# A change to a kernel

A Trainium2 kernel in Tile. Each change is traced through the code before it is run; then its result is given, and at the end why.

## The inputs

From the reference program:

~~~python
D_MODEL = 1024
BATCH = 1
SEQ = 1024
DEPTH = 1
GRID_W = 64
CTX_LEN = 256
N_HEADS = 16
N_KV_HEADS = 4
HEAD_DIM = 64
KV_REP = N_HEADS // N_KV_HEADS
ATTN_W = N_HEADS * HEAD_DIM
KV_W = N_KV_HEADS * HEAD_DIM
Q_BLOCK = 128
ROPE_THETA = 10000.0
ROPE_AXIS_DIM = HEAD_DIM // 2
D_SSM = D_MODEL // 2
SSM_GROUP = 16
N_SSM_GROUPS = D_SSM // SSM_GROUP
SSM_STATE = 64
DT_MIN = 1e-3
DT_MAX = 1e-1
D_FF = 4 * D_MODEL
NORM_EPS = 1e-6
OFF_Q = 0
OFF_K = OFF_Q + ATTN_W
OFF_V = OFF_K + KV_W
OFF_U = OFF_V + KV_W
OFF_GA = OFF_U + D_SSM
OFF_GS = OFF_GA + D_MODEL
W_IN_COLS = OFF_GS + D_MODEL
kernel_name = 'hybrid_s5_gqa_gated_dit_block'
~~~

The reference program's inputs, by name, type and shape:

~~~text
x: float32 [1, 1024, 1024]
c: float32 [1, 1024]
ctx: float32 [1, 256, 1024]
c_ctx: float32 [1024]
w_mod: float32 [1, 1024, 6144]
b_mod: float32 [1, 6144]
norm1_g: float32 [1, 1024]
norm2_g: float32 [1, 1024]
w_in: float32 [1, 1024, 4096]
q_norm_g: float32 [1, 64]
k_norm_g: float32 [1, 64]
ssm_lambda_re: float32 [1, 2, 32, 64]
ssm_lambda_im: float32 [1, 2, 32, 64]
ssm_log_dt: float32 [1, 2, 32]
ssm_b_re: float32 [1, 2, 32, 64, 16]
ssm_b_im: float32 [1, 2, 32, 64, 16]
ssm_c_re: float32 [1, 2, 32, 16, 64]
ssm_c_im: float32 [1, 2, 32, 16, 64]
ssm_d: float32 [1, 512]
w_glu: float32 [1, 512, 512]
b_glu: float32 [1, 512]
w_br_attn: float32 [1, 1024, 1024]
w_br_ssm: float32 [1, 512, 1024]
w_out: float32 [1, 1024, 1024]
w_mlp1: float32 [1, 1024, 4096]
b_mlp1: float32 [1, 4096]
w_mlp2: float32 [1, 4096, 1024]
b_mlp2: float32 [1, 1024]
~~~

## The kernel

This version passes the check below. Parts that the changes do not touch are left out, as marked.

~~~python
from contextlib import ExitStack
import numpy as np
import concourse.bass as bass
import concourse.tile as tile
from concourse import mybir
from concourse._compat import with_exitstack
F32 = mybir.dt.float32
F32R = mybir.dt.float32r
I32 = mybir.dt.int32
AF = mybir.ActivationFunctionType
OP = mybir.AluOpType
AX = mybir.AxisListType
PSUM = bass.MemoryType.PSUM
DRAM = bass.MemoryType.DRAM
D = 1024
SEQ = 1024
CTX = 256
NH, NKV, HD = 16, 4, 64
DSSM = 512
NG, PS, GH = 32, 64, 16
DFF = 4096
EPS = 1e-6
GRID_W = 64
def rope_tables():
    half = 16
    inv = (np.float32(10000.0) ** (-np.arange(half, dtype=np.float32) / np.float32(half))).astype(np.float32)
    tok = np.arange(SEQ)
    row = (tok // GRID_W).astype(np.float32)
    col = (tok % GRID_W).astype(np.float32)
    cos = np.zeros((SEQ, 64), np.float32)
    sin = np.zeros((SEQ, 64), np.float32)
    for a, pos in enumerate((row, col)):
        ang = (pos[:, None] * inv).astype(np.float32)
        for h in range(2):
            sl = slice(a * 32 + h * 16, a * 32 + h * 16 + 16)
            cos[:, sl] = np.cos(ang)
            sin[:, sl] = np.sin(ang) * (-1.0 if h == 0 else 1.0)
    t = np.stack([cos, sin]).astype(np.float32).reshape(2, 128, 8, 64)
    return np.ascontiguousarray(t)
@with_exitstack
def block_kernel(ctx, tc, io, out, dbg=None):
    nc = tc.nc
    V, S, G, T = nc.vector, nc.scalar, nc.gpsimd, nc.tensor
    LD = nc.sync
    def pool(name, **kw):
        p = tc.tile_pool(name=name, bufs=1, **kw)
        return p
    def dump(name, ap):
        if dbg is not None:
            dbg(nc, name, ap)
    def rows(ap, r):
        while len(ap.shape) > 1:
            ap = ap[0]
        return ap.rearrange("(k p) -> k p", p=r)
    def bcast_rows(ap, n, parts=128):
        while len(ap.shape) > 1:
            ap = ap[0]
        return bass.AP(tensor=ap.tensor, offset=ap.offset, ap=[[0, parts], [1, n]])
    cst = ctx.enter_context(pool("cst"))
    wp = ctx.enter_context(pool("wp"))
    dr = ctx.enter_context(pool("dr", space=DRAM))
    ident = cst.tile([128, 128], F32, name="ident")
    V.memset(ident, 1.0)
    G.affine_select(ident, ident, pattern=[[1, 128]], compare_op=OP.is_equal, fill=0.0, base=0,
                    channel_multiplier=-1)
    w_in = io["w_in"][0]
    w_mod = io["w_mod"][0]
    R_C, R_B, R_G1, R_G2, R_B1, R_GLU = 0, 16, 64, 72, 80, 112
    NR = 116
    cnt = {"n": 0}
    def wload(src, shape):
        raw = wp.tile([128, 1024], F32, name="wr", tag="wr", bufs=3)
        LD.dma_start(raw[:, :int(np.prod(shape))].rearrange("p (a b) -> p a b", a=shape[0]), src)
        return raw
    def wtile(src, shape, scale_row=None, low=None, raw=None):
        n = int(np.prod(shape))
        if raw is None:
            raw = wload(src, shape)
        H = wp.tile([128, 1024], F32R, name="wH", tag="wH", bufs=4)
        L = wp.tile([128, 1024], F32R, name="wL", tag="wL", bufs=4)
        if scale_row is not None:
            sr = scale_row if shape[0] == 1 else scale_row[:, None, :].to_broadcast([128, shape[0], shape[1]])
            rr = raw[:, :n] if shape[0] == 1 else raw[:, :n].rearrange("p (a b) -> p a b", a=shape[0])
            V.tensor_tensor(rr, rr, sr, op=OP.mult)
        S.activation(H[:, :n], raw[:, :n], AF.Copy)
        (low or G).tensor_tensor(L[:, :n], raw[:, :n], H[:, :n], op=OP.subtract)
        return H, L
    def mm3(ps, pairs):
        n = len(pairs)
        for i, (lH, lL, rH, rL) in enumerate(pairs):
            T.matmul(ps, lH, rH, start=i == 0, stop=False)
            T.matmul(ps, lH, rL, start=False, stop=False)
            T.matmul(ps, lL, rH, start=False, stop=i == n - 1)
    def rsqrt(y, v, tmp):
        V.tensor_scalar(y.bitcast(I32), v.bitcast(I32), -0.5, 1597463007.0, op0=OP.mult, op1=OP.add)
        for _ in range(3):
            V.tensor_tensor(tmp, y, y, op=OP.mult)
            V.scalar_tensor_tensor(tmp, tmp, -0.5, v, op0=OP.mult, op1=OP.mult)
            V.scalar_tensor_tensor(y, tmp, 1.5, y, op0=OP.add, op1=OP.mult)
    hp_ = pool("hp", reuse_waits="tile")
    hpool = hp_.__enter__()
    sq_ = pool("sq", side="right", reuse_waits="tile")
    sq = sq_.__enter__()
    psA_ = pool("psA", space=PSUM, reuse_waits="tile")
    psA = psA_.__enter__()
    def mmb():
        return psA.tile([128, 512], F32, name="mm", tag="mm", bufs=3)
    def six():
        cnt["n"] ^= 1
        return mmb() if cnt["n"] else psA.tile([128, 512], F32, name="s", tag="s", bufs=3)
    def trb():
        return psA.tile([128, 512], F32, name="tr", tag="tr", bufs=2)
    hH = {}
    hL = {}
    def h_tiles(p, f):
        n = 512 if f < 2 else 256
        for k in range(8):
            hH[f, k] = p.tile([128, n], F32R, name=f"hH{f}{k}")
            hL[f, k] = p.tile([128, n], F32R, name=f"hL{f}{k}")
    h_tiles(hpool, 0)
    def h_l(t, k):
        f, i = (t // 4, t % 4) if t < 8 else (2, t - 8)
        return hH[f, k][:, i * 128:(i + 1) * 128], hL[f, k][:, i * 128:(i + 1) * 128]
    def chunk(c0, mid=None):
        ws = []
        for kp in range(4):
            if kp == 3 and mid:
                mid()
            src = w_in[kp * 256:(kp + 1) * 256, c0:c0 + 512].rearrange("(a p) n -> p a n", p=128)
            ws.append(wtile(src, (2, 512)))
        return ws
    def units(ws, ts, n=512, wide=False):
        pss = [(six() if wide else mmb()) for _ in ts]
        per = 8 // len(ws)
        w = 1024 // per
        for k in range(8):
            wH, wL = ws[k // per]
            o = slice((k % per) * w, (k % per) * w + n)
            for ps, t in zip([ps[:, :n] for ps in pss], ts):
                lH, lL = h_l(t, k)
                T.matmul(ps, lH, wH[:, o], start=k == 0, stop=False)
                T.matmul(ps, lL, wH[:, o], start=False, stop=False)
                T.matmul(ps, lH, wL[:, o], start=False, stop=k == 7)
        return pss
    a0_ = pool("a0", reuse_waits="tile")
    ptp = a0_.__enter__()
    pm_ = pool("pm", side="right", reuse_waits="tile")
    pm = pm_.__enter__()
    st_ = pool("st", side="right", reuse_waits="tile")
    st = st_.__enter__()
    rw = pm.tile([128, 128], F32, name="rw")
    x_in = io["x"][0].rearrange("(c t) d -> t c d", t=8)
    c_in = io["ctx"][0].rearrange("(c t) d -> t c d", t=8)
    NC_ = 32
    def pp(name, shape=(128, NC_), dt=F32, p=None):
        return (p or sq).tile(list(shape), dt, name=name)
    xt = {}
    def load_x(t, p, tag, bufs):
        x = p.tile([128, 1024], F32, name=tag, tag=tag, bufs=bufs)
        if t < 8:
            LD.dma_start(x, x_in[t])
        else:
            j = t - 8
            for q in range(4):
                LD.dma_start(x[32 * q:32 * q + 32], c_in[4 * j + q])
        xt[t] = x
    prow = pp("prow", (32, 3, 128), p=pm)
    ldt = pp("ldt", (32, 2), p=pm)
    dprow = pp("dprow", (16, 32), p=pm)
    load_x(0, ptp, "x0", 4)
    LD.dma_start(rw[R_C:R_C + 8], rows(io["c"], 128))
    LD.dma_start(rw[R_C + 8:R_C + 16], rows(io["c_ctx"], 128))
    LD.dma_start(rw[R_B:R_B + 48], rows(io["b_mod"], 128))
    LD.dma_start(rw[R_G1:R_G1 + 8], rows(io["norm1_g"], 128))
    LD.dma_start(rw[R_G2:R_G2 + 8], rows(io["norm2_g"], 128))
    LD.dma_start(rw[R_B1:R_B1 + 32], rows(io["b_mlp1"], 128))
    LD.dma_start(rw[R_GLU:R_GLU + 4], rows(io["b_glu"], 128))
    LD.dma_start(prow[:, 0, :], io["ssm_lambda_re"][0].rearrange("d (q r) p -> (d q) (r p)", r=2))
    LD.dma_start(prow[:, 1, :], io["ssm_lambda_im"][0].rearrange("d (q r) p -> (d q) (r p)", r=2))
    LD.dma_start(ldt, io["ssm_log_dt"][0].rearrange("d (q r) -> (d q) r", r=2))
    LD.dma_start(dprow, rows(io["ssm_d"], 32))
    for t in (1, 2, 3):
        load_x(t, ptp, "x0", 4)
    ssx = cst.tile([128, 10], F32, name="ssx")
    rsx = cst.tile([128, 10], F32, name="rsx")
    tsx = cst.tile([128, 10], F32, name="tsx")
    def tiles_of(f):
        return range(4 * f, 4 * f + 4) if f < 2 else range(8, 10)
    def norm_sq(f):
        for t in tiles_of(f):
            junk = st.tile([128, 1024], F32, name="junk", tag="junk", bufs=1)
            S.activation(junk, xt[t], AF.Square, accum_out=ssx[:, t:t + 1])
    def norm_x(f, sq=True):
        tiles = tiles_of(f)
        a, b = tiles[0], tiles[-1] + 1
        if sq:
            norm_sq(f)
        V.tensor_scalar(ssx[:, a:b], ssx[:, a:b], 1.0 / D, EPS, op0=OP.mult, op1=OP.add)
        rsqrt(rsx[:, a:b], ssx[:, a:b], tsx[:, a:b])
        for t in tiles:
            V.tensor_scalar(xt[t], xt[t], rsx[:, t:t + 1], None, op0=OP.mult)
    norm_sq(0)
    man_ = tc.manual_schedule(engines={mybir.EngineType.PE, mybir.EngineType.DVE})
    man_.__enter__()
    pt = trb()
    T.transpose(pt[:, :NR], rw[:NR], ident[:NR, :NR])
    cols = cst.tile([128, NR], F32, name="cols")
    V.tensor_copy(cols, pt[:, :NR])
    sil = cst.tile([128, 16], F32, name="sil")
    onec = cst.tile([128, 1], F32, name="onec")
    V.memset(onec, 1.0)
    S.activation(sil, pt[:, R_C:R_C + 16], AF.Silu)
    silz = ptp.tile([128, 8, 32], F32, name="silz")
    V.memset(silz, 0.0)
    V.tensor_copy(silz[:, :, 0:2], sil.rearrange("p (w k) -> p k w", w=2))
    def x_tr(f, k):
        p = trb()
        for i, t in enumerate(tiles_of(f)):
            T.transpose(p[:, i * 128:(i + 1) * 128], xt[t][:, k * 128:(k + 1) * 128], ident)
        return p
    def modulate(f, steps=0):
        n = 128 * len(tiles_of(f))
        w = 1 if f == 2 else 0
        for k in range(8):
            p = x_tr(f, k)
            S.activation(hH[f, k], p[:, :n], AF.Identity, bias=shc[:, k, w:w + 1], scale=scc[:, k, w:w + 1])
            hf = st.tile([128, 512], F32, name="hf", tag="hf", bufs=4)
            V.tensor_scalar(hf[:, :n], p[:, :n], scc[:, k, w:w + 1], shc[:, k, w:w + 1], op0=OP.mult, op1=OP.add)
            (V if k % 2 else G).tensor_tensor(hL[f, k], hf[:, :n], hH[f, k], op=OP.subtract)
            later(steps)
    shc = cst.tile([128, 8, 2], F32, name="shc")
    scc = cst.tile([128, 8, 2], F32, name="scc")
    x0T = [ptp.tile([128, 512], F32, name=f"x0T{k}") for k in range(8)]
    m1 = {}
    sel = ptp.tile([128, 4], F32, name="sel")
    iv = ident.rearrange("p (a s m) -> p a s m", a=2, s=2)
    V.tensor_tensor(sel.rearrange("p (s m) -> p s m", s=2), iv[:, 0, :, 0:2], iv[:, 1, :, 0:2], op=OP.add)
    def mod1(q, kk):
        if kk == 0:
            m1[q] = psA.tile([128, 512], F32, name="s", tag="s", bufs=3)
        w = st.tile([128, 1024], F32, name="xt", tag="xt", bufs=4) if kk else \
            wp.tile([128, 1024], F32, name="wr", tag="wr", bufs=3)
        wv = w.rearrange("p (a s n) -> p a s n", a=2, s=2)
        src = w_mod[kk * 256:(kk + 1) * 256, 0:2048].rearrange("(a p) (s n) -> p a s n", p=128, s=2)
        for a in range(2):
            LD.dma_start(wv[:, a], src[:, a, :, q * 256:(q + 1) * 256])
        for a in range(2):
            for sc in range(2):
                j = 32 * (2 * a + sc)
                T.matmul(m1[q][j:j + 32, :256], silz[:, 2 * kk + a, :], wv[:, a, sc, :],
                         start=kk == 0, stop=kk == 3, tile_position=(0, j))
    def mod1_cols(q):
        m1s = ptp.tile([128, 256], F32, name="m1s", tag="m1s", bufs=2)
        S.activation(m1s, m1[q][:, :256], AF.Copy)
        m1t = psA.tile([128, 512], F32, name="s", tag="s", bufs=3)
        for i in range(2):
            T.matmul(m1t[:, i * 4:(i + 1) * 4], m1s[:, i * 128:(i + 1) * 128], sel, start=True, stop=True)
        m1v = m1t[:, :8].rearrange("p (i s m) -> p s i m", i=2, s=2)
        ks = slice(2 * q, 2 * q + 2)
        for sc, dst in enumerate((shc, scc)):
            b0 = R_B + 8 * sc + 2 * q
            V.tensor_tensor(dst[:, ks], m1v[:, sc], cols[:, b0:b0 + 2][:, :, None].to_broadcast([128, 2, 2]),
                            op=OP.add)
        V.scalar_tensor_tensor(scc[:, ks], scc[:, ks], 1.0,
                               cols[:, R_G1 + 2 * q:R_G1 + 2 * q + 2][:, :, None].to_broadcast([128, 2, 2]),
                               op0=OP.add, op1=OP.mult)
        for k in (2 * q, 2 * q + 1):
            S.activation(hH[0, k], x0T[k], AF.Identity, bias=shc[:, k, 0:1], scale=scc[:, k, 0:1])
            V.tensor_scalar(x0T[k], x0T[k], scc[:, k, 0:1], shc[:, k, 0:1], op0=OP.mult, op1=OP.add)
            (G if k % 2 else V).tensor_tensor(hL[0, k], x0T[k], hH[0, k], op=OP.subtract)
    ga_d = dr.tile([8, 128, 1024], F32, name="ga_d")
    gs_d = dr.tile([8, 128, 1024], F32, name="gs_d")
    def gate_load(i):
        c0 = 2048 + 128 * i
        return wtile(w_in[:, c0:c0 + 128].rearrange("(a p) n -> p a n", p=128), (8, 128))
    def gate_half(i, gw, f, o=None):
        wH, wL = gw[i]
        ps = mmb()
        mm3(ps, [(wH[:, k * 128:(k + 1) * 128], wL[:, k * 128:(k + 1) * 128], hH[f, k], hL[f, k]) for k in range(8)])
        o = sp.tile([128, 512], F32, name="go", tag="go", bufs=2) if o is None else o
        S.activation(o, ps, AF.Sigmoid)
        dst = (ga_d if i < 8 else gs_d)[i % 8]
        LD.dma_start(dst[:, f * 512:(f + 1) * 512], o)
    ws_u, acc = [], []
    def w_u(q):
        ws_u.append(wtile(w_in[q * 256:(q + 1) * 256, 1536:2048].rearrange("(a p) n -> p a n", p=128), (2, 512)))
    def u_part(q, t):
        if q == 0:
            acc.append(mmb() if t < 3 else psA.tile([128, 512], F32, name="s", tag="s", bufs=3))
        wH, wL = ws_u[q]
        for k in (2 * q, 2 * q + 1):
            o = slice((k % 2) * 512, (k % 2) * 512 + 512)
            lH, lL = h_l(t, k)
            T.matmul(acc[t], lH, wH[:, o], start=k == 0, stop=False)
            T.matmul(acc[t], lL, wH[:, o], start=False, stop=False)
            T.matmul(acc[t], lH, wL[:, o], start=False, stop=k == 7)
    def x0_tr(k):
        S.activation(x0T[k], x_tr(0, k), AF.Copy)
    class Later:
        def __init__(self, e):
            self.e = e
        def __getattr__(self, nm):
            return lambda *a, **k: put_off.append((getattr(self.e, nm), a, k))
    def later(n):
        for _ in range(min(n, len(put_off))):
            fn, a, k = put_off.pop(0)
            fn(*a, **k)
    put_off = []
    W = Later(V)
    V.tensor_copy(prow[:, 2, :].rearrange("q (r p) -> q r p", r=2), ldt[:, :, None].to_broadcast([32, 2, 64]))
    ptr = trb()
    for i in range(3):
        T.transpose(ptr[:, 32 * i:32 * i + 32], prow[:, i, :], ident[:32, :32])
    T.transpose(ptr[:32, 96:112], dprow, ident[:16, :16])
    lam = pp("lam", (128, 3, NC_), p=pm)
    W.tensor_copy(lam, ptr[:, :96].rearrange("p (a b) -> p a b", a=3))
    dcol = pp("dcol", (32, 16), p=pm)
    W.tensor_copy(dcol, ptr[:32, 96:112])
    lre, lim, ldtc = lam[:, 0, :], lam[:, 1, :], lam[:, 2, :]
    deye = pp("deye", (32, 16, GH))
    e16 = pp("e16", (32, GH), p=pm)
    W.tensor_tensor(e16, ident[:32, 0:16], ident[:32, 16:32], op=OP.add)
    W.tensor_tensor(deye, dcol[:, :, None].to_broadcast([32, 16, GH]), e16[:, None, :].to_broadcast([32, 16, GH]),
                    op=OP.mult)
    MAGIC = 12582912.0
    NA = 11
    tmps = [pp(f"tp{i}", (128, NA, NC_), p=pm) for i in range(4)]
    itmp = pp("itp", (128, 4, NC_), dt=I32, p=pm)
    def vexp(o, x, m):
        xc, n, r, q = [t[:, :m] for t in tmps]
# ... lines 331 to 341 left out
    def vsincos(sn, cs, x):
# ... lines 343 to 354 left out
        W.tensor_tensor(sn, sn, r, op=OP.mult)
        W.tensor_tensor(sn, sn, r, op=OP.add)
        W.tensor_scalar(cs, h2, -1.0 / 3628800.0, None, op0=OP.mult)
        for cf in (1 / 40320.0, -1 / 720.0, 1 / 24.0, -0.5):
            W.scalar_tensor_tensor(cs, cs, cf, h2, op0=OP.add, op1=OP.mult)
        W.tensor_scalar(cs, cs, 1.0, None, op0=OP.add)
        W.tensor_scalar(t, k, 0.25, MAGIC, op0=OP.mult, op1=OP.add)
        W.tensor_scalar(t, t, -MAGIC, None, op0=OP.add)
        W.scalar_tensor_tensor(k, t, -4.0, k, op0=OP.mult, op1=OP.add)
        W.scalar_tensor_tensor(t, k, -1.0, k, op0=OP.mult, op1=OP.max)
        W.tensor_scalar(r, t, -1.0, 1.0, op0=OP.mult, op1=OP.add)
        W.tensor_scalar(t, t, -1.0, 2.0, op0=OP.mult, op1=OP.add)
        W.tensor_tensor(k, k, t, op=OP.mult)
        W.tensor_tensor(h2, cs, k, op=OP.mult)
        W.tensor_tensor(t, sn, k, op=OP.mult)
        W.tensor_tensor(cs, cs, r, op=OP.mult)
        W.tensor_tensor(sn, sn, r, op=OP.mult)
        W.tensor_tensor(cs, cs, t, op=OP.subtract)
        W.tensor_tensor(sn, sn, h2, op=OP.add)
    dt = pp("dt", (128, 1, NC_), p=pm)
    zr = pp("zr", (128, 4, NC_), p=pm)
    zi = pp("zi", (128, NA, NC_), p=pm)
    er = pp("er", (128, 4, NC_), p=pm)
    PRe = pp("PRe", (128, 9, NC_), p=pm)
    PIm = pp("PIm", (128, 9, NC_), p=pm)
    WIm = pp("WIm", (128, NA, NC_))
    WRe = pp("WRe", (128, NA, NC_))
    r8 = pp("r8")
    vexp(dt, ldtc[:, None, :], 1)
    W.tensor_tensor(zr[:, 0], lre, dt[:, 0], op=OP.mult)
    W.tensor_tensor(zi[:, 0], lim, dt[:, 0], op=OP.mult)
    W.tensor_scalar(zr[:, 1:2], zr[:, 0:1], 2.0, None, op0=OP.mult)
    W.tensor_scalar(zr[:, 2:4], zr[:, 0:2], 4.0, None, op0=OP.mult)
    for m, n in ((1, 1), (2, 2), (4, 4), (8, 3)):
        W.tensor_scalar(zi[:, m:m + n], zi[:, 0:n], float(2 ** m), None, op0=OP.mult)
    vexp(er, zr, 4)
    vsincos(WIm, WRe, zi)
    W.memset(PRe[:, 0, :], 1.0)
    W.memset(PIm[:, 0, :], 0.0)
    for i in range(4):
        W.tensor_tensor(PRe[:, 1 << i], er[:, i], WRe[:, i], op=OP.mult)
        W.tensor_tensor(PIm[:, 1 << i], er[:, i], WIm[:, i], op=OP.mult)
    W.tensor_copy(r8, er[:, 3])
    def cmul(E1, E2, oR, oI, aR, aI, bR, bI, t1, t2, t3=None, t4=None):
        t3 = t1 if t3 is None else t3
        t4 = t2 if t4 is None else t4
        E1.tensor_tensor(t1, aR, bR, op=OP.mult)
        E1.tensor_tensor(t2, aI, bI, op=OP.mult)
        E2.tensor_tensor(oR, t1, t2, op=OP.subtract)
        E1.tensor_tensor(t3, aR, bI, op=OP.mult)
        E1.tensor_tensor(t4, aI, bR, op=OP.mult)
        E2.tensor_tensor(oI, t3, t4, op=OP.add)
    for m, n in ((2, 1), (4, 3)):
        br = PRe[:, m:m + 1, :].to_broadcast([128, n, NC_])
        bi = PIm[:, m:m + 1, :].to_broadcast([128, n, NC_])
        cmul(W, W, PRe[:, m + 1:m + n + 1, :], PIm[:, m + 1:m + n + 1, :], PRe[:, 1:n + 1, :], PIm[:, 1:n + 1, :],
             br, bi, tmps[0][:, :n], tmps[1][:, :n])
    later(40)
    norm_x(0, False)
    for kk in range(4):
        mod1(0, kk)
        if kk == 2:
            w_u(0)
    x0_tr(0)
    x0_tr(1)
    u_sb = sq.tile([128, NG, 8, GH], F32, name="u_sb")
    ucT = sq.tile([128, NG, 32], F32, name="ucT")
    mod1_cols(0)
    later(5)
    todo = [(q, kk) for q in range(1, 4) for kk in range(4)]
    def ahead(n):
        for _ in range(min(n, len(todo))):
            q, kk = todo.pop(0)
            mod1(q, kk)
            if kk == 3:
                w_u(q)
    for k in range(2, 8):
        x0_tr(k)
        if k in (3, 5, 6, 7):
            ahead(1)
    for q in range(4):
        for t in range(4):
            u_part(q, t)
            ahead(1)
            later((4, 4, 4, 0)[q])
            if q < 3 and t == 1:
                mod1_cols(q + 1)
    for t in range(4):
        S.activation(u_sb[:, :, t, :], acc[t].rearrange("p (g h) -> p g h", h=GH), AF.Copy)
    for t in (4, 5, 6, 7):
        load_x(t, st, "xt", 4)
    graw = wload(w_in[:, 2048:2176].rearrange("(a p) n -> p a n", p=128), (8, 128))
    gH = ptp.tile([128, 1024], F32R, name="gH")
    gL = ptp.tile([128, 1024], F32R, name="gL")
    S.activation(gH, graw, AF.Copy)
    G.tensor_tensor(gL, graw, gH, op=OP.subtract)
    gate_half(0, {0: (gH, gL)}, 0, st.tile([128, 512], F32, name="hf", tag="hf", bufs=4))
    a0_.__exit__(None, None, None)
    hp1_ = pool("hp1", reuse_waits="tile")
    h_tiles(hp1_.__enter__(), 1)
    hc_ = pool("hc", reuse_waits="tile")
    h_tiles(hc_.__enter__(), 2)
    norm_x(1)
    modulate(1, 4)
    later(len(put_off))
    man_.__exit__(None, None, None)
    for t in (8, 9):
        load_x(t, st, "xt", 4)
    def u_units(ts):
        for ps, t in zip(units(ws_u, ts), ts):
            if t < 8:
                S.activation(u_sb[:, :, t, :], ps.rearrange("p (g h) -> p g h", h=GH), AF.Copy)
            else:
                for q in range(4):
                    S.activation(uc_sb[:, :, 4 * (t - 8) + q, :],
                                 ps[32 * q:32 * q + 32].rearrange("p (g h) -> p g h", h=GH), AF.Copy)
    u_units([4, 5])
    B_in = {}
    for nm in ("re", "im"):
        b = st.tile([128, 512], F32, name="hf", tag="hf", bufs=4).rearrange("p (n h) -> p n h", h=GH)
        src = io["ssm_b_" + nm][0].rearrange("d (q r) p h -> (r p) (d q) h", r=2)
        LD.dma_start(b, src)
        B_in[nm] = b
    PWR = pp("PWR", (128, 2, 10, 16))
    PWI = pp("PWI", (128, 2, 10, 16))
    for pw, src in ((PWR, PRe), (PWI, PIm)):
        V.memset(pw, 0.0)
        G.tensor_copy(pw[:, 0, 0:9, :], src[:, ::-1, 0:16])
        G.tensor_copy(pw[:, 1, 1:10, :], src[:, :, 16:32])
    den, fr, fi, nr = pp("den", p=pm), pp("fr", p=pm), pp("fi", p=pm), pp("nr", p=pm)
    t0 = tmps[0][:, 0]
    V.tensor_tensor(den, lre, lre, op=OP.mult)
    V.tensor_tensor(t0, lim, lim, op=OP.mult)
    V.tensor_tensor(den, den, t0, op=OP.add)
    V.reciprocal(den, den)
    V.tensor_scalar(nr, PRe[:, 1, :], -1.0, None, op0=OP.add)
    ni = PIm[:, 1, :]
    V.tensor_tensor(fr, nr, lre, op=OP.mult)
    V.tensor_tensor(t0, ni, lim, op=OP.mult)
    V.tensor_tensor(fr, fr, t0, op=OP.add)
    V.tensor_tensor(fr, fr, den, op=OP.mult)
    V.tensor_tensor(fi, ni, lre, op=OP.mult)
    V.tensor_tensor(t0, nr, lim, op=OP.mult)
    V.tensor_tensor(fi, fi, t0, op=OP.subtract)
    V.tensor_tensor(fi, fi, den, op=OP.mult)
    BbR = pp("BbR", (128, NC_, GH))
    BbI = pp("BbI", (128, NC_, GH))
    bt1, bt2 = [st.tile([128, 512], F32, name="hf", tag="hf", bufs=4).rearrange("p (n h) -> p n h", h=GH)
                for _ in range(2)]
    sh3 = [128, NC_, GH]
    cmul(V, V, BbR, BbI, B_in["re"], B_in["im"], fr[:, :, None].to_broadcast(sh3), fi[:, :, None].to_broadcast(sh3),
         bt1, bt2)
    dump("PRe", PRe)
    dump("PIm", PIm)
    dump("BbR", BbR)
    dump("BbI", BbI)
    dump("WRe", WRe)
    CT, craws = {}, {}
    for nm in ("re", "im"):
        craw = pm.tile([128, 2, 2, 128], F32, name="craw" + nm)
        src = io["ssm_c_" + nm][0].rearrange("d (o q r) h p -> d o q h r p", o=2, r=2)
# ... lines 516 to 522 left out
    for nm in ("re", "im"):
        p = trb()
        for d in range(2):
            for o in range(2):
                T.transpose(p[:, (2 * d + o) * 128:(2 * d + o) * 128 + 128], craws[nm][:, d, o, :], ident)
        V.tensor_scalar(CT[nm], p.rearrange("p (q h) -> p q h", h=GH), 1.0 if nm == "re" else -1.0, None, op0=OP.mult)
    u_units([6, 7])
    modulate(2)
    st_.__exit__(None, None, None)
    pm_.__exit__(None, None, None)
    sp1_ = pool("sp1", reuse_waits="tile")
    sp1 = sp1_.__enter__()
    NCH = 160
    def col(d, q):
        return d * 16 + q
    Et = {}
    def phasors(q2):
        ER = sp1.tile([128, 2, 2, NCH], F32, name="ER", tag="ER", bufs=2)
        EI = sp1.tile([128, 2, 2, NCH], F32, name="EI", tag="EI", bufs=2)
# ... lines 542 to 544 left out
        for k in range(8):
# ... lines 546 to 550 left out
            t1 = sp1.tile([128, 2, 2, 64], F32, name="et1", tag="et1", bufs=1)
            t2 = sp1.tile([128, 2, 2, 64], F32, name="et2", tag="et2", bufs=1)
            cmul(V, V, ER[:, :, :, m:m + n], EI[:, :, :, m:m + n], ER[:, :, :, 0:n], EI[:, :, :, 0:n], wv[0], wv[1],
                 t1[:, :, :, :n], t2[:, :, :, :n])
    def both(tab, q, n):
        return tab.rearrange("p (d q) h -> p d q h", d=2)[:, :, q:q + 1, :].to_broadcast([128, 2, n, GH])
    def pws(tab, q, i0, n):
        return tab[:, :, i0:i0 + n, q:q + 1].to_broadcast([128, 2, n, GH])
    def pair_params(q):
        X = sp1.tile([128, 2, 2, 8, GH], F32, name="X", tag="X", bufs=1)
        t1 = sp1.tile([128, 2, 8, GH], F32, name="xt1", tag="xt1", bufs=1)
        t2 = sp1.tile([128, 2, 8, GH], F32, name="xt2", tag="xt2", bufs=1)
        cmul(V, V, X[:, 0], X[:, 1], both(BbR, q, 8), both(BbI, q, 8), pws(PWR, q, 1, 8), pws(PWI, q, 1, 8), t1, t2)
        CA = sp1.tile([128, 2, 2, 10, GH], F32, name="CA", tag="CA", bufs=2)
        cr, ci, pr, pi = both(CT["re"], q, 10), both(CT["im"], q, 10), pws(PWR, q, 0, 10), pws(PWI, q, 0, 10)
        t1 = sp1.tile([128, 2, 10, GH], F32, name="ct1", tag="ct1", bufs=1)
        t2 = sp1.tile([128, 2, 10, GH], F32, name="ct2", tag="ct2", bufs=1)
# ... lines 568 to 570 left out
        t1 = sp1.tile([128, 2, 10, GH], F32, name="ct1", tag="ct1", bufs=1)
        t2 = sp1.tile([128, 2, 10, GH], F32, name="ct2", tag="ct2", bufs=1)
# ... lines 573 to 575 left out
        BB = sp1.tile([128, 2, 2, 32], F32, name="BB", tag="BB", bufs=1)
# ... lines 577 to 586 left out
    uc_sb = uc.tile([32, NG, 8, GH], F32, name="uc_sb")
# ... lines 588 to 590 left out
    for g8 in range(0, NG, 16):
        p = trb()
        for i in range(16):
            T.transpose(p[:, i * 32:(i + 1) * 32], uc_sb[:, g8 + i].rearrange("p s h -> p (s h)"),
                        ident[:32, :32])
        V.tensor_copy(ucT[:, g8:g8 + 16, :], p.rearrange("p (g c) -> p g c", c=32))
    uc_.__exit__(None, None, None)
# ... lines 598 to 604 left out
    strip_d = dr.tile([16, 32, 240], F32, name="strip_d")
    def pair_strips(q, X, CA, BB):
        XT = sp.tile([128, 2, 2, 128], F32, name="XT", tag="XT", bufs=1)
        pX = trb()
        for d in range(2):
            for r in range(2):
                T.transpose(pX[:, (2 * d + r) * 128:(2 * d + r + 1) * 128], X[:, r, d].rearrange("p s h -> p (s h)"),
                            ident)
        S.activation(XT.rearrange("p d r c -> p (d r c)"), pX, AF.Copy)
        pS = psA.tile([128, 512], F32, name="s", tag="s", bufs=3)
        for r in range(2):
            T.matmul(pS[:32, 0:128], BB[:, 0, r, :], CA[:, r, 0, 1:9, :], start=r == 0, stop=False)
        for r in range(2):
            T.matmul(pS[:32, 112:128], BB[:, 1, r, :], CA[:, r, 1, 1, :], start=False, stop=False)
        T.matmul(pS[:32, 112:128], ident[:32, :32], deye[:, q, :], start=False, stop=True)
        for r in range(2):
            T.matmul(pS[:32, 128:240], BB[:, 1, r, :], CA[:, r, 1, 2:9, :], start=r == 0, stop=r == 1)
        stp = sp.tile([32, 240], F32, name="stp", tag="stp", bufs=1)
        S.activation(stp, pS[:32, 0:240], AF.Copy)
        LD.dma_start(strip_d[q], stp)
        M0 = sp.tile([128, 2, 128], F32, name="M0", tag="M0", bufs=2)
# ... lines 626 to 630 left out
    def pair_u(q):
        Ug = sp.tile([128, 2, 192], F32, name="Ug", tag="Ug", bufs=2)
        pU = trb()
        for r in range(2):
            T.transpose(pU[:, r * 128:(r + 1) * 128], u_sb[:, 2 * q + r].rearrange("p s h -> p (s h)"), ident)
        S.activation(Ug[:, :, 32:160], pU[:, :256].rearrange("p (r c) -> p r c", r=2), AF.Copy)
        V.tensor_copy(Ug[:, :, 0:32], ucT[:, 2 * q:2 * q + 2, :])
        V.tensor_copy(Ug[:, :, 160:192], ucT[:, 2 * q:2 * q + 2, :])
        return Ug
    def pair_states(q, XT, Ug):
        pr = psA.tile([128, 512], F32, name="s", tag="s", bufs=3)
        pi = psA.tile([128, 512], F32, name="s", tag="s", bufs=3)
# ... lines 643 to 648 left out
        ER, EI = Et[q // 2]
# ... lines 650 to 652 left out
        def rt(name, n=NCH, bufs=1):
            return sp.tile([128, 2, n], F32, name=name, tag=name, bufs=bufs)
        t1, t2, t3, t4 = rt("q1"), rt("q2"), rt("q3"), rt("q4")
        V.tensor_tensor(t1, sr, er_, op=OP.mult)
        V.tensor_tensor(t2, si, ei_, op=OP.mult)
        G.tensor_tensor(t1, t1, t2, op=OP.add)
        V.tensor_tensor(t3, si, er_, op=OP.mult)
        V.tensor_tensor(t4, sr, ei_, op=OP.mult)
# ... lines 661 to 666 left out
        H = sp.tile([128, 2, 2, 128], F32, name="H", tag="H", bufs=2)
# ... lines 668 to 679 left out
    def pair_out(q, CA, M0, Ug, H):
        for r in range(2):
            py = trb() if r else psA.tile([128, 512], F32, name="s", tag="s", bufs=3)
            o = py[:, :128]
            ks = slice(64 * r, 64 * r + 64)
            T.matmul(o, Ug[:, r, 32:160], M0[:, r, :], start=True, stop=False)
            for d in range(2):
                off = 0 if d == 0 else 2
                for c in range(2):
                    hh = H[ks, c, d, :]
                    T.matmul(o, hh, CA[ks, c, d, off:off + 8, :], start=False, stop=(d == 1 and c == 1))
            S.activation(u_sb[:, 2 * q + r].rearrange("p s h -> p (s h)"), o, AF.Copy)
# ... lines 692 to 694 left out
    for q in range(16):
# ... lines 696 to 702 left out
        H = pair_states(q, XT, Ug)
# ... lines 704 to 716 left out
    y2_d = dr.tile([4, 128, 1024], F32, name="y2_d")
# ... lines 718 to 724 left out
    for t in range(8):
        y_ = yp.tile([128, 512], F32, name=f"yld{t}")
        S.activation(y_.rearrange("p (g h) -> p g h", h=GH), u_sb[:, :, 7 - t, :], AF.Gelu_apprx_tanh)
        yld.append(y_)
    for f in range(2):
        yf, gH, gL = [], [], []
        for c in range(4):
            p = trb()
            for t in range(4):
                T.transpose(p[:, t * 128:(t + 1) * 128], yld[4 * f + t][:, c * 128:(c + 1) * 128], ident)
            a = yp.tile([128, 512], F32, name="yf", tag="yf", bufs=4)
            h = yp.tile([128, 512], F32R, name="ygH", tag="ygH", bufs=4)
            l = yp.tile([128, 512], F32R, name="ygL", tag="ygL", bufs=4)
# ... lines 738 to 743 left out
        for c in range(4):
# ... lines 745 to 751 left out
            sg = yp.tile([128, 512], F32, name="sg", tag="sg", bufs=2)
            S.activation(sg, ps, AF.Sigmoid, bias=cols[:, R_GLU + c:R_GLU + c + 1])
            V.tensor_tensor(sg, sg, yf[c], op=OP.mult)
            LD.dma_start(y2_d[c][:, f * 512:(f + 1) * 512], sg)
# ... lines 756 to 759 left out
    NK = 10
    KH, K2 = [None] * 4, [None] * 4
    for h in range(4):
        if h == 3:
            Vt = kvp.tile([128, NK, 256], F32, name="Vt")
        KH[h] = kvp.tile([128, NK * 128], F32R, name=f"KH{h}")
        K2[h] = kvp.tile([65, NK * 128], F32R, name=f"K2{h}")
    def rope_tab(g, src):
        LD.dma_start(g, bcast_rows(io[src], 64))
        cs_ = rp.tile([128, 8, 64], F32, name="cos")
        sn_ = rp.tile([128, 8, 64], F32, name="sin")
# ... lines 771 to 781 left out
    gk = rp.tile([128, 64], F32, name="gk")
    tab = rope_tab(gk, "k_norm_g")
    def norm_rope(us, nh):
        n = nh * 64
        m = nh * len(us)
        vv = rp.tile([128, 16], F32, name="vv", tag="vv", bufs=2)[:, :m]
        yy = rp.tile([128, 16], F32, name="yy", tag="yy", bufs=2)[:, :m]
        tt = rp.tile([128, 16], F32, name="tt", tag="tt", bufs=2)[:, :m]
        for i, (ps, t, o) in enumerate(us):
            sq = rp.tile([128, 512], F32, name="sq", tag="sq", bufs=1)
# ... lines 792 to 797 left out
        for i, (ps, t, o) in enumerate(us):
            qn = rp.tile([128, 512], F32, name="qn", tag="qn", bufs=2)
# ... lines 800 to 807 left out
            t1 = rp.tile([128, 512], F32, name="t1", tag="t1", bufs=1)
# ... lines 809 to 817 left out
    def k_prep(tiles):
        c0 = tiles[0] * 128
        n = 128 * len(tiles)
        for pr_ in range(2):
            p = trb()
            for i, t in enumerate(tiles):
                T.transpose(p[:, i * 128:(i + 1) * 128], ksb[t][:, pr_ * 128:(pr_ + 1) * 128], ident)
            w = slice(c0, c0 + n)
            ha, hb = 2 * pr_, 2 * pr_ + 1
# ... lines 827 to 832 left out
    for ts in ([0, 1], [2], [3], [8], [9], [4, 5], [6, 7]):
        late = ts[0] in (4, 6)
        us = []
        for ps, t in zip(units(ws, ts, 256 if late else 512, True), ts):
            if late:
                ksb[t] = Vt[:, t, :]
            else:
                S.activation(Vt[:, t, :], ps[:, 256:512], AF.Copy)
                ksb[t] = rp.tile([128, 256], F32, name="ksb", tag="ksb", bufs=6)
# ... lines 842 to 849 left out
    for h in range(4):
        S.activation(K2[h][64:65, :], ident[0:1, 0:1].to_broadcast([1, NK * 128]), AF.Copy, scale=-1.0)
    qe_ = pool("qe", side="right", reuse_waits="tile")
    qe = qe_.__enter__()
    rp_ = pool("rq", reuse_waits="tile")
    rp = rp_.__enter__()
    gq = rp.tile([128, 64], F32, name="gq")
    tab = rope_tab(gq, "q_norm_g")
    q_d = dr.tile([8, 128, 1024], F32, name="q_d")
    steps = [(p, f) for p in range(8) for f in range(2)]
    NS = len(steps)
    QQ = {}
    def msb():
        return trb()
    def mxb():
        return psA.tile([128, 512], F32, name="s", tag="s", bufs=3)
    def qprep(s):
        p_, f = steps[s]
        ql = qe.tile([128, 4, 128], F32, name="ql", tag="ql", bufs=2)
        LD.dma_start(ql, q_d[4 * f:4 * f + 4, :, p_ * 128:(p_ + 1) * 128].rearrange("t p c -> p t c"))
        Q1 = qe.tile([128, 2, 512], F32R, name="Q1", tag="Q1", bufs=3)
        Q2 = qe.tile([65, 2, 512], F32R, name="Q2", tag="Q2", bufs=3)
        QQ[s] = (Q1, Q2, qe.tile([128, 8, 3], F32, name="m3", tag="m3", bufs=2))
        yield
        tr = msb()
        for i in range(4):
            T.transpose(tr[:, i * 128:(i + 1) * 128], ql[:, i, :], ident)
        S.activation(Q1[0:64, 0], tr[0:64], AF.Copy)
        S.activation(Q1[64:128, 1], tr[64:128], AF.Copy)
# ... lines 879 to 883 left out
    def maxima(s):
# ... lines 885 to 902 left out
        def fin():
            mm_ = qe.tile([128, 8], F32, name="mm_", tag="mm_", bufs=2)
            V.tensor_reduce(mm_, m3, axis=AX.X, op=OP.max)
            tr = msb()
            T.transpose(tr[:8, :128], mm_, ident)
            mr = qe.tile([8, 128], F32R, name="mr", tag="mr", bufs=2)
            S.activation(mr, tr[:8, :128], AF.Copy)
            LD.dma_start(Q2[64:65].bitcast(F32).rearrange("o j (t c) -> o (j t) c", c=128), mr.bitcast(F32))
        return [mx(t, c) for t in range(4) for c in range(3) if c < 2 or t % 2 == 0], fin
    ROWS = True
    ms = []
    for n in range(2):
        ws = chunk(512 * n)
        for ts in ([0, 1], [2], [3], [4], [5], [6, 7]) if n == 0 else ([0, 1], [2], [3], [4], [5], [6], [7]):
            us = [(ps, t, rp.tile([128, 512], F32, name="qo", tag="qo", bufs=2)) for ps, t in zip(units(ws, ts, wide=n == 0), ts)]
# ... lines 918 to 956 left out
    ones = ap.tile([128, 64], F32, name="ones")
    V.memset(ones, 1.0)
    Ps = [ap.tile([128, 1024], F32, name=f"P{i}") for i in range(6)]
    rl_ = al.tile([128, 512], F32, name="rl")
    lrow_ = al.tile([128, 512], F32, name="lrow")
    pv2 = [al.tile([128, 512], F32, name=f"pvs{i}") for i in range(2)]
    lc2 = [al.tile([128, 8], F32, name=f"lcol{i}") for i in range(2)]
    aD = al.tile([128, 1024], F32, name="aD")
    def mxb():
        return psB.tile([128, 512], F32, name="mx", tag="mx", bufs=3)
    msb = mxb
    l_d = dr.tile([NS, 2, 512], F32, name="l_d")
    PP = {}
    ST = {}
    def scores(s, kt, mid=None):
# ... lines 972 to 974 left out
        sT = psB.tile([128, 1024], F32, name="sT", tag="sT", bufs=2)
# ... lines 976 to 983 left out
        P = Ps[(s * NK + kt) % 6]
        S.activation(P, sT, AF.Exp, scale=HD ** -0.5)
        PP[s, kt] = P
    def values(s, kt):
        kv = steps[s][0] // 2
        if kt == 0:
            pv = psB.tile([128, 512], F32, name="pv", tag="pv", bufs=1)
            accP = ap.tile([128, 1024], F32, name="accP", tag="accP", bufs=2)
            accD = ap.tile([128, 1024], F32, name="accD", tag="accD", bufs=1) if s % 2 == 0 else aD
            ST[s] = (pv, accP, accD)
        pv, accP, accD = ST[s]
        P = PP[s, kt]
# ... lines 996 to 1004 left out
    def take(s):
        pv, accP, accD = ST[s]
        pvs = pv2[s % 2]
        S.activation(pvs, pv, AF.Copy)
        ST[s] = (pvs, accP, accD)
    def add_rows(s, i):
        accP, accD = ST[s][-2:]
        V.tensor_tensor(accD, PP[s, 8] if i == 0 else accD, PP[s, 9] if i == 0 else accP, op=OP.add)
    def sums(s, lp=None):
        pvs, _, accD = ST[s]
        lp = msb() if lp is None else lp
        for j in range(2):
            T.matmul(lp[64 * j:64 * j + 64, :], ones, accD[:, j * 512:(j + 1) * 512], start=True, stop=True)
        lrow = lrow_
        S.activation(lrow, lp, AF.Copy)
        lcol = lc2[s % 2]
        for j in range(2):
            LD.dma_start(lcol[64 * j:64 * j + 64], lrow[64 * j:64 * j + 1, :])
        ST[s] = (pvs, lcol)
    def inverse(s):
        pvs, lcol = ST[s]
        V.reciprocal(lcol, lcol)
        LD.dma_start(l_d[s].rearrange("j (p e) -> (j p) e", e=8), lcol)
        rl = rl_
        for j in range(2):
            LD.dma_start(rl[64 * j:64 * j + 64], bcast_rows(l_d[s][j], 512, 64))
        ST[s] = (pvs, rl)
    def finish(s, E=G):
        p_, f = steps[s]
        pvs, rl = ST[s]
        a_ = ao.tile([128, 512], F32, name=f"at{p_}{f}")
        at[p_, f] = a_
        E.tensor_tensor(a_, pvs, rl, op=OP.mult)
        dump(f"at{p_}{f}", a_)
    m2_d = dr.tile([4, 1, 1024], F32, name="m2_d")
    m2 = {}
    def mod2(i, acc=None, row=None, ps=None):
        sec, k = i // 10, i % 10
        if acc is None:
            if k == 0:
                m2["acc"] = wp.tile([128, 1024], F32, name="wL", tag="wL", bufs=4)
            acc = m2["acc"]
        c = slice((sec + 2) * 1024, (sec + 3) * 1024)
        if k < 8:
            w = wp.tile([128, 1024], F32, name="wr", tag="wr", bufs=3)
            LD.dma_start(w, w_mod[k * 128:(k + 1) * 128, c])
            if k == 0:
                V.tensor_scalar(acc, w, sil[:, k:k + 1], None, op0=OP.mult)
            else:
                V.scalar_tensor_tensor(acc, w, sil[:, k:k + 1], acc, op0=OP.mult, op1=OP.add)
        else:
            h = slice((k - 8) * 512, (k - 7) * 512)
            if k == 8:
                w = wp.tile([128, 1024], F32, name="wr", tag="wr", bufs=3)
# ... lines 1059 to 1066 left out
    def wbr_raw(d):
        return wtile(io["w_br_ssm"][0][:, d * 128:(d + 1) * 128].rearrange("(a p) n -> p a n", p=128), (4, 128))
    def early(i):
# ... lines 1070 to 1072 left out
        elif i < 2:
            tg = ("wH", "wL")[i]
            for cc in range(2):
                y = wp.tile([128, 1024], F32, name=tg, tag=tg, bufs=4)
# ... lines 1077 to 1081 left out
    MK = (4,)
    m2_todo = list(range(10))
    ORDER = {mybir.EngineType.PE, mybir.EngineType.DVE, mybir.EngineType.Activation, mybir.EngineType.Pool}
# ... lines 1085 to 1116 left out
    def split(hi, lo, x, E):
        S.activation(hi, x, AF.Copy)
        E.tensor_tensor(lo, x, hi, op=OP.subtract)
# ... lines 1120 to 1130 left out
    def mmc():
        return psC.tile([128, 512], F32, name="mm", tag="mm", bufs=6)
    def trc():
        return psC.tile([128, 512], F32, name="tr", tag="tr", bufs=2)
    mdp = ctx.enter_context(pool("mdp", side="right", reuse_waits="tile"))
    g2row = mdp.tile([128, 1024], F32, name="g2row")
    sh2 = mdp.tile([128, 8], F32, name="sh2")
    sc2 = mdp.tile([128, 8], F32, name="sc2")
    g1p_ = pool("g1p", side="right", reuse_waits="tile")
    g1row = g1p_.__enter__().tile([128, 1024], F32, name="g1row")
# ... lines 1141 to 1143 left out
    def y2_split(f):
        for c in range(4):
            if (c, f) == (2, 0):
                add_rows(NS - 1, 1)
            yH[c, f] = y2p.tile([128, 512], F32R, name=f"y2H{c}{f}")
            yL[c, f] = y2p.tile([128, 512], F32R, name=f"y2L{c}{f}")
            split(yH[c, f], yL[c, f], yraw[c // 2, f][:, (c % 2) * 512:(c % 2) * 512 + 512], G if c == 3 else V)
    pbs = {}
    def merge_b(d, f):
        if f == 0 and d not in wb_pre:
            wb_pre[d] = wbr_raw(d)
        wb = wb_pre[d] if f == 0 else wb_pre.pop(d)
        pbs[d, f] = mmc()
        mm3(pbs[d, f], [(wb[0][:, k * 128:(k + 1) * 128], wb[1][:, k * 128:(k + 1) * 128], yH[k, f], yL[k, f])
                        for k in range(4)])
    def wat(d):
        c = slice(d * 128, (d + 1) * 128)
        return wtile(io["w_br_attn"][0][:, c].rearrange("(a p) n -> p a n", p=128), (8, 128))
# ... lines 1162 to 1164 left out
    def gate_b(d, f):
        gs = gsp.tile([128, 512], F32, name="gs", tag="gs", bufs=6) if d < 7 else m2acc[:, f * 512:(f + 1) * 512]
        LD.dma_start(gs, gs_d[d][:, f * 512:(f + 1) * 512])
        V.tensor_tensor(gs, pbs.pop((d, f)), gs, op=OP.mult)
        ss[d, f] = gs
# ... lines 1170 to 1183 left out
    def at_split(f):
        for p_ in range(8):
            aH[p_, f] = ah.tile([128, 512], F32R, name=f"aH{p_}{f}")
            aL[p_, f] = ah.tile([128, 512], F32R, name=f"aL{p_}{f}")
            split(aH[p_, f], aL[p_, f], at[p_, f], G if p_ % 3 == 1 and p_ < 7 else V)
# ... lines 1189 to 1202 left out
    mrg = {(d, f): mg.tile([128, 512], F32, name=f"mr{d}{f}") for d in range(8) for f in range(2)}
    m2acc = mg.tile([128, 1024], F32, name="m2acc")
    m2row = mg.tile([128, 512], F32, name="m2row")
    gas = [mg.tile([128, 512], F32, name=f"ga{i}") for i in range(4)]
    mL, mH = {}, {}
    last = []
    def gate_a(d, f, pa, ga):
        V.tensor_tensor(ga, pa, ga, op=OP.mult)
        (V if d == 7 else G).tensor_tensor(mrg[d, f], ga, ss[d, f], op=OP.add)
# ... lines 1212 to 1224 left out
    def w_out_tile(n, kp):
        src = io["w_out"][0][kp * 256:(kp + 1) * 256, n * 512:(n + 1) * 512].rearrange("(a p) n -> p a n", p=128)
        return wtile(src, (2, 512), scale_row=g1row[:, n * 512:(n + 1) * 512])
# ... lines 1228 to 1241 left out
    LD.dma_start(sc2, m2_d[2].rearrange("o (k p) -> (o p) k", p=128))
    V.scalar_tensor_tensor(sc2, sc2, 1.0, cols[:, R_G2:R_G2 + 8], op0=OP.add, op1=OP.mult)
    for f in range(2):
        merge_b(7, f)
# ... lines 1246 to 1255 left out
    mHL = {(d, f): [mh.tile([128, 512], F32R, name=f"m{i}{d}{f}") for i in "HL"]
# ... lines 1257 to 1268 left out
    x2 = [x2p.tile([128, 1024], F32, name=f"x2{t}") for t in range(8)]
    gb2 = x2p.tile([128, 1024], F32, name="gb2")
    LD.dma_start(gb2, bcast_rows(io["b_mlp2"], 1024))
    h2H, h2L = {}, {}
    def h2_tiles(p, f):
        for k in range(8):
            h2H[k, f] = p.tile([128, 512], F32R, name=f"h2H{k}{f}")
            h2L[k, f] = p.tile([128, 512], F32R, name=f"h2L{k}{f}")
    h2_tiles(ctx.enter_context(pool("h2a", reuse_waits="tile")), 0)
    n2 = ctx.enter_context(pool("n2", reuse_waits="tile"))
    xs4 = [n2.tile([128, 1024], F32, name=f"xs{i}") for i in range(4)]
    ss2 = n2.tile([128, 8], F32, name="ss2")
    rs2 = n2.tile([128, 8], F32, name="rs2")
    ts2 = n2.tile([128, 8], F32, name="ts2")
# ... lines 1283 to 1285 left out
    def norm2(f):
        a, b = 4 * f, 4 * f + 4
        for t in range(a, b):
            xs[t] = xs4[t % 4]
            S.activation(xs[t], x2[t], AF.Square, accum_out=ss2[:, t:t + 1])
        V.tensor_scalar(ss2[:, a:b], ss2[:, a:b], 1.0 / D, EPS, op0=OP.mult, op1=OP.add)
        rsqrt(rs2[:, a:b], ss2[:, a:b], ts2[:, a:b])
        for t in range(a, b):
            V.tensor_scalar(xs[t], x2[t], rs2[:, t:t + 1], None, op0=OP.mult)
            dump(f"x2{t}", x2[t])
    def mod_h2(f, ks):
        for k in ks:
            p = trc()
            for i in range(4):
                T.transpose(p[:, i * 128:(i + 1) * 128], xs[4 * f + i][:, k * 128:(k + 1) * 128], ident)
            S.activation(h2H[k, f], p, AF.Identity, bias=sh2[:, k:k + 1], scale=sc2[:, k:k + 1])
            hf = n2.tile([128, 512], F32, name="hf", tag="hf", bufs=2)
            V.tensor_scalar(hf, p, sc2[:, k:k + 1], sh2[:, k:k + 1], op0=OP.mult, op1=OP.add)
            (V if k % 2 else G).tensor_tensor(h2L[k, f], hf, h2H[k, f], op=OP.subtract)
# ... lines 1305 to 1339 left out
    NB = 16
    sqs = {}
    def mlp1_tile(ft):
        w = wtile(w1[:, ft * 128:(ft + 1) * 128].rearrange("(a p) n -> p a n", p=128), (8, 128))
        sqs[ft] = [ml.tile([128, 1024], F32R, name=nm, tag=nm, bufs=4) for nm in ("sH", "sL")]
        return w
    def mlp1_half(ft, w, f):
        wH, wL = w
        sH, sL = sqs[ft]
        ps = mmc()
        mm3(ps, [(wH[:, k * 128:(k + 1) * 128], wL[:, k * 128:(k + 1) * 128], h2H[k, f], h2L[k, f])
                 for k in range(8)])
        r = ml.tile([128, 512], F32, name="r", tag="r", bufs=2)
        S.activation(r, ps, AF.Relu, bias=cols[:, R_B1 + ft:R_B1 + ft + 1])
        o = slice(f * 512, (f + 1) * 512)
        S.activation(sH[:, o], r, AF.Square)
        V.tensor_tensor(r, r, r, op=OP.mult)
        G.tensor_tensor(sL[:, o], r, sH[:, o], op=OP.subtract)
    def mlp1(b):
        for ft in (2 * b, 2 * b + 1):
            w = mlp1_tile(ft)
            for f in range(2):
                mlp1_half(ft, w, f)
    def mlp1_first():
        w = {}
        for ft in range(4):
            w[ft] = mlp1_tile(ft)
            mlp1_half(ft, w[ft], 0)
            if ft in (1, 2):
                mod_h2(1, range(4 * ft - 4, 4 * ft))
        for ft in range(4):
            mlp1_half(ft, w[ft], 1)
# ... lines 1372 to 1395 left out
_INS = ["x", "c", "ctx", "c_ctx", "w_mod", "b_mod", "norm1_g", "norm2_g", "w_in", "q_norm_g", "k_norm_g",
        "ssm_lambda_re", "ssm_lambda_im", "ssm_log_dt", "ssm_b_re", "ssm_b_im", "ssm_c_re", "ssm_c_im",
        "ssm_d", "w_glu", "b_glu", "w_br_attn", "w_br_ssm", "w_out", "w_mlp1", "b_mlp1", "w_mlp2", "b_mlp2"]
def build(shapes, dbg=None):
    import concourse.bacc as _bacc
    nc = _bacc.Bacc("TRN2", target_bir_lowering=False, num_devices=1)
    io = {n: nc.dram_tensor(f"in_{n}_dram", shapes[n], F32, kind="ExternalInput").ap() for n in _INS}
    io["rope"] = nc.dram_tensor("in_rope_dram", (2, 128, 8, 64), F32, kind="ExternalInput").ap()
    out = nc.dram_tensor("out_0_dram", (1, SEQ, D), F32, kind="ExternalOutput").ap()
    with tile.TileContext(nc) as tc:
        block_kernel(tc, io, out, dbg)
    return nc
def kernel(**inputs):
    from concourse.bass_utils import run_bass_kernel_spmd as _run
    arrays = {f"in_{n}_dram": np.ascontiguousarray(inputs[n]) for n in _INS}
    nc = build({n: arrays[f"in_{n}_dram"].shape for n in _INS})
    arrays["in_rope_dram"] = rope_tables()
    r = _run(nc, [arrays], core_ids=[0])
    return r.results[0]["out_0_dram"]
~~~

## The check

Each version is built for the chip and then run in the instruction-level simulator with its race detector on. The run must end, and the outputs must be finite and agree with the reference within bounds. A version can fail by a data race, a semaphore race, a deadlock, NaN or inf, wrong values, a read of memory that it has not written, or a refusal by the build. The simulator fills memory that was never written with NaN and refuses most reads of bytes that still belong to an earlier tile. Tile gives a tile its slot at its first write; tiles of one tag take their slots in the order in which the code first writes them, while other ready work may be reordered; a deadlock over slots is found when the kernel is built.

## Change 1, to the kernel above

~~~diff
--- before.py
+++ after.py
@@ -149,6 +149,7 @@
     st_ = pool("st", side="right", reuse_waits="tile")
     st = st_.__enter__()
     rw = pm.tile([128, 128], F32, name="rw")
+    rc = pm.tile([16, 128], F32, name="rc")
     x_in = io["x"][0].rearrange("(c t) d -> t c d", t=8)
     c_in = io["ctx"][0].rearrange("(c t) d -> t c d", t=8)
     NC_ = 32
@@ -168,19 +169,17 @@
     ldt = pp("ldt", (32, 2), p=pm)
     dprow = pp("dprow", (16, 32), p=pm)
     load_x(0, ptp, "x0", 4)
-    LD.dma_start(rw[R_C:R_C + 8], rows(io["c"], 128))
-    LD.dma_start(rw[R_C + 8:R_C + 16], rows(io["c_ctx"], 128))
+    LD.dma_start(rc[0:8], rows(io["c"], 128))
+    LD.dma_start(rc[8:16], rows(io["c_ctx"], 128))
+    load_x(1, ptp, "x0", 4)
+    LD.dma_start(prow[:, 0, :], io["ssm_lambda_re"][0].rearrange("d (q r) p -> (d q) (r p)", r=2))
+    LD.dma_start(prow[:, 1, :], io["ssm_lambda_im"][0].rearrange("d (q r) p -> (d q) (r p)", r=2))
+    load_x(2, ptp, "x0", 4)
+    LD.dma_start(ldt, io["ssm_log_dt"][0].rearrange("d (q r) -> (d q) r", r=2))
+    LD.dma_start(dprow, rows(io["ssm_d"], 32))
+    load_x(3, ptp, "x0", 4)
     LD.dma_start(rw[R_B:R_B + 48], rows(io["b_mod"], 128))
     LD.dma_start(rw[R_G1:R_G1 + 8], rows(io["norm1_g"], 128))
-    LD.dma_start(rw[R_G2:R_G2 + 8], rows(io["norm2_g"], 128))
-    LD.dma_start(rw[R_B1:R_B1 + 32], rows(io["b_mlp1"], 128))
-    LD.dma_start(rw[R_GLU:R_GLU + 4], rows(io["b_glu"], 128))
-    LD.dma_start(prow[:, 0, :], io["ssm_lambda_re"][0].rearrange("d (q r) p -> (d q) (r p)", r=2))
-    LD.dma_start(prow[:, 1, :], io["ssm_lambda_im"][0].rearrange("d (q r) p -> (d q) (r p)", r=2))
-    LD.dma_start(ldt, io["ssm_log_dt"][0].rearrange("d (q r) -> (d q) r", r=2))
-    LD.dma_start(dprow, rows(io["ssm_d"], 32))
-    for t in (1, 2, 3):
-        load_x(t, ptp, "x0", 4)
     ssx = cst.tile([128, 10], F32, name="ssx")
     rsx = cst.tile([128, 10], F32, name="rsx")
     tsx = cst.tile([128, 10], F32, name="tsx")
@@ -203,13 +202,12 @@
     man_ = tc.manual_schedule(engines={mybir.EngineType.PE, mybir.EngineType.DVE})
     man_.__enter__()
     pt = trb()
-    T.transpose(pt[:, :NR], rw[:NR], ident[:NR, :NR])
+    T.transpose(pt[:, :16], rc, ident[:16, :16])
     cols = cst.tile([128, NR], F32, name="cols")
-    V.tensor_copy(cols, pt[:, :NR])
     sil = cst.tile([128, 16], F32, name="sil")
     onec = cst.tile([128, 1], F32, name="onec")
     V.memset(onec, 1.0)
-    S.activation(sil, pt[:, R_C:R_C + 16], AF.Silu)
+    S.activation(sil, pt[:, :16], AF.Silu)
     silz = ptp.tile([128, 8, 32], F32, name="silz")
     V.memset(silz, 0.0)
     V.tensor_copy(silz[:, :, 0:2], sil.rearrange("p (w k) -> p k w", w=2))
@@ -409,14 +407,20 @@
         bi = PIm[:, m:m + 1, :].to_broadcast([128, n, NC_])
         cmul(W, W, PRe[:, m + 1:m + n + 1, :], PIm[:, m + 1:m + n + 1, :], PRe[:, 1:n + 1, :], PIm[:, 1:n + 1, :],
              br, bi, tmps[0][:, :n], tmps[1][:, :n])
-    later(40)
+    later(50)
     norm_x(0, False)
     for kk in range(4):
         mod1(0, kk)
         if kk == 2:
             w_u(0)
+    LD.dma_start(rw[R_G2:R_G2 + 8], rows(io["norm2_g"], 128))
+    LD.dma_start(rw[R_B1:R_B1 + 32], rows(io["b_mlp1"], 128))
+    LD.dma_start(rw[R_GLU:R_GLU + 4], rows(io["b_glu"], 128))
     x0_tr(0)
     x0_tr(1)
+    pt = trb()
+    T.transpose(pt[:, :NR], rw[:NR], ident[:NR, :NR])
+    V.tensor_copy(cols, pt[:, :NR])
     u_sb = sq.tile([128, NG, 8, GH], F32, name="u_sb")
     ucT = sq.tile([128, NG, 32], F32, name="ucT")
     mod1_cols(0)
@@ -455,7 +459,7 @@
     hc_ = pool("hc", reuse_waits="tile")
     h_tiles(hc_.__enter__(), 2)
     norm_x(1)
-    modulate(1, 4)
+    modulate(1, 0)
     later(len(put_off))
     man_.__exit__(None, None, None)
     for t in (8, 9):
~~~

### Trace

1. Hunks, in order.
 - Hunk 1 adds `rc = pm.tile([16, 128], F32, name="rc")`, 512 bytes per partition in the right-side pool `pm`.
 - Hunk 2 sends `c` and `c_ctx` to `rc[0:8]` and `rc[8:16]` instead of `rw[0:8]` and `rw[8:16]`. It reorders the loads of `prow`, `ldt`, `dprow` and x tiles 1 to 3, and removes the `R_G2`, `R_B1` and `R_GLU` loads from this place.
 - Hunk 3 makes the first transpose read `rc` into `pt[:, :16]`, drops the early copy to `cols`, and lets Silu read `pt[:, :16]`.
 - Hunk 4 changes `later(40)` to `later(50)`, adds the three moved loads after the `mod1(0, kk)` loop, and after `x0_tr(1)` adds a second `pt = trb()`, a transpose of `rw[:NR]` and the copy into `cols`.
 - Hunk 5 changes `modulate(1, 4)` to `modulate(1, 0)`.

2. The `rc` path. `rows(io["c"], 128)` gives 1024 / 128 = 8 rows of 128, so `rc[0:8]` and `rc[8:16]` together write all 16 partitions. `T.transpose(pt[:, :16], rc, ident[:16, :16])` has an input of [16,128] and an output of [128,16], in one PSUM bank. `S.activation(sil, pt[:, :16], AF.Silu)` reads exactly those 16 columns. In the old code `R_C` was 0, so the columns agree: 0 to 7 come from `c`, 8 to 15 from `c_ctx`. The view `sil.rearrange("p (w k) -> p k w", w=2)` is unaffected. Nothing is unwritten on this path.

3. x loads. Tag `x0` has bufs=4, and tiles 0, 1, 2, 3 are still first written in that order, one slot each. `norm_sq(0)` comes after all four. Tile builds the waits on each DMA's semaphore, and the loads write distinct tiles, so moving `prow` and `ldt` between them collides with nothing. `prow[:, 0:2]`, `ldt` and `dprow` are all written before the transposes into `ptr` in code order.

4. `cols` and its readers. Is any read of `cols` now ahead of its write? The copy stands after `x0_tr(1)` and before `mod1_cols(0)`. The first reader is `cols[:, b0:b0 + 2]` in `mod1_cols(0)`, with b0 = 16 and 24, then `cols[:, R_G1 + 2 * q:...]`. Between the old and new places, `norm_x(0, False)`, `mod1`, `w_u` and `x0_tr` do not touch `cols`. On the manually ordered DVE the copy precedes these readers, so the order is right.

5. Ring `tr`, bufs=2. The first writes go in order: first `pt`, `ptr`, `x_tr(0, 0)`, `x_tr(0, 1)`, new `pt`, `x_tr(0, 2)`. The x tiles need the first `pt` and `ptr` free. The first `pt` is read by Silu only. `ptr` is read by `W.tensor_copy(lam, ...)` and `W.tensor_copy(dcol, ...)`, which are the first entries of `put_off`; `later(50)` issues them before `x0_tr(0)`. The new `pt` needs the bank of `x_tr(0, 0)`, released by the `S.activation(x0T[0], ...)` copy, which waits only on that transpose. PE order thus meets no cycle; no deadlock comes from this insertion.

6. The second transpose itself: `T.transpose(pt[:, :NR], rw[:NR], ident[:NR, :NR])`, with `NR = 116`. Its input is partitions 0 to 115 of `rw`. Who writes each row in the new code?
 - 16 to 63: `rw[R_B:R_B + 48]`.
 - 64 to 71: `rw[R_G1:R_G1 + 8]`.
 - 72 to 79: `rw[R_G2:R_G2 + 8]`.
 - 80 to 111: `rw[R_B1:R_B1 + 32]`.
 - 112 to 115: `rw[R_GLU:R_GLU + 4]`.
 - 0 to 15: the only writers were `LD.dma_start(rw[R_C:R_C + 8], ...)` and `LD.dma_start(rw[R_C + 8:R_C + 16], ...)`. Both were removed in hunk 2 and their data now lands in `rc`.
 The diff has no memset of `rw`, and no printed line writes those rows; `rw` is a local tile allocated in the printed part, and the left-out lines before this transpose are only the bodies of `vexp` and `vsincos`, which work on the arguments handed to them. So 16 × 128 fp32 elements are read with no write at all.

7. Does the missing data matter if `cols[:, 0:16]` has no later reader? The printed readers use `R_B`, `R_G1`, `R_G2`, `R_B1` and `R_GLU`, all at 16 or above. The read still happens, though: the PE takes partitions 0 to 115 as contraction rows. The Trainium skill's TensorE page describes a transpose as a matmul in transpose mode with the data as one operand and an identity as the other. Under an arithmetic product a NaN in row 0 times an identity zero is NaN, and would spread to every column of `pt`; under a pass-through it would reach only `pt[:, 0:16]`, and `V.tensor_copy(cols, pt[:, :NR])` would copy those columns anyway. Either way never-written bytes are consumed. `pm` is opened at the start of the kernel, before any pool has been closed, so these bytes hold the simulator's fill and not a former tile's values.

8. Moved loads. The three DMAs to `rw` now come after `mod1(0, 3)` and before the new transpose in code order. They write rows 72 to 115, disjoint from 16 to 71, and the first transpose no longer reads `rw`, so no write-after-read is opened. `pm` is closed only much later. The order closes through Tile's tracked dependency from each DMA to the transpose.

9. Deferred DVE work. `later(50)` issues ten more closures early, and `modulate(1, 0)` makes each `later(0)` a no-op; `later(len(put_off))` before `man_.__exit__` drains whatever is left, if anything. The list keeps its own order, so producers stay ahead of consumers. `PWR`, `den` and `fr`, which read `PRe` and `lam`, are issued after the drain. The closures touch `tmps`, `PRe`, `WRe` and the like, not `p` or `hf`. The change alters timing only.

10. Space. `rc` adds 512 bytes per partition on the right side; the total cannot be formed from the printed lines, and the growth is small.

11. Weighing. The ring order, the `cols` order and the deferred list hold. The certain fault is step 6: on every schedule the late transpose reads rows 0 to 15 of `rw`, whose writers moved to `rc`. It would be met early, before `mod1_cols(0)`. The forecast is a failure as a read of memory never written; a report of the resulting NaN is the nearest alternative.

Verdict before the run: it reads memory that it has not written, or goes out of bounds (chance of passing: 3 in 100).

### Result

The version produced NaN or inf.

~~~text
NonfiniteError: tr_297 has 2048 nan elements, 13.793103448275861%
~~~

## Trying a fix

Step 6 already found this fault. The 2048 nan elements are its 16 rows times 128, and 13.793 percent is 16 of the 116 columns in `pt[:, :NR]`, the `tr` tile. A repair must write `rw` rows 0 to 15 before the late transpose.

~~~diff
--- before.py
+++ after.py
@@ -151,4 +151,5 @@
     rw = pm.tile([128, 128], F32, name="rw")
     rc = pm.tile([16, 128], F32, name="rc")
+    V.memset(rw[R_C:R_C + 16], 0.0)
     x_in = io["x"][0].rearrange("(c t) d -> t c d", t=8)
     c_in = io["ctx"][0].rearrange("(c t) d -> t c d", t=8)
~~~

The memset gives rows 0 to 15 finite values, and the five loads cover rows 16 to 115, so the transpose and the copy into `cols` see only written data. It starts at partition 0, is disjoint from every load and needs no space. Columns 0 to 15 of `cols` become zero; no printed line reads them, though a left-out reader would now get wrong values. Space for `rc` and the earlier deferred work remain smaller risks. Chance of passing: 91 in 100.

The patched version passed the check.

The pass confirms that the one added memset is enough for this check; the patched version was not run on a chip. The patch cures the fault, since every row that the late transpose reads is now written first. Its price is one more VectorE instruction and 16 zero columns in `cols` without a printed reader. Writing rows 0 to 15 is not the only repair, although the try says that a repair must do so: packing the remaining rows from 0, with smaller offsets and `NR`, also ends the read.

## Why change 1 failed

The check's text says that memory that was never written holds NaN. The run shows that this NaN fails the version where the copy into `cols` reads the transpose's output, although no printed line uses columns 0 to 15 of `cols`. In the kernel before the change, the loads of `c` and `c_ctx` into `rw` protected the same transpose.

On a chip those rows would hold stale bytes. The columns of `cols` that they fill have no printed reader, so finite bytes look harmless.

The trace in hindsight. Step 6 decided the case and holds. The trace expected a report of the never-written read and named NaN as the nearest alternative; the message is that NaN.

Step 7 left open whether NaN spreads to all of `pt` or stays in `pt[:, 0:16]`. The count of 2048, not 14848, settles the second for the simulator. The patched version keeps the ring order of step 5 and the place of the `cols` copy in step 4, so its pass supports both for the check.

To carry over. When a change splits some rows of a packed tile into a new tile, check every later operation over the whole old tile by listing a writer for each row it still reads. For example, its row range and offsets are reduced, or the vacated rows are filled. In this check a NaN that a later copy reads, as the copy into `cols` does here, fails the version even if nothing uses the columns it writes.
